# A change to a kernel

A Trainium2 kernel in raw Bass. Each change is traced through the code before it is run; then its result is given, and at the end why.

## The inputs

From the reference program:

~~~python
D_MODEL = 1024
BATCH = 1
SEQ = 256
DEPTH = 2
CHUNK = 64
Q_BLOCK = 128
EPS = 1e-6
A_HEADS = 8
A_HEAD_DIM = 64
A_WIDTH = A_HEADS * A_HEAD_DIM
KV_LATENT = 128
IDX_HEADS = 8
IDX_DIM = 64
TOPK_MAX = 256
B_WIDTH = D_MODEL - A_WIDTH
B_GROUPS = 4
B_GROUP_DIM = B_WIDTH // B_GROUPS
SGU_CHUNK = 128
POOL_WINDOWS = (2, 4, 8, 16)
C_GROUPS = len(POOL_WINDOWS)
C_GROUP_DIM = D_MODEL // C_GROUPS
N_GROUPS = 4
EXPERTS_PER_GROUP = 8
N_EXPERTS = N_GROUPS * EXPERTS_PER_GROUP
TOP_K_IN_GROUP = 2
D_EXPERT = 256
IN_SIZES = (A_WIDTH, KV_LATENT, IDX_HEADS * IDX_DIM, IDX_DIM, IDX_HEADS, B_WIDTH, B_WIDTH)
D_IN = sum(IN_SIZES)
IN_OFFSETS = tuple(int(o) for o in np.cumsum(IN_SIZES)[:-1])
N_EVEN = (DEPTH + 1) // 2
N_ODD = DEPTH // 2
kernel_name = "hybrid_dsa_sgu_pool_hmoe_trunk"
_drawn_inputs = setup_inputs
def setup_inputs(seed: int = 0) -> dict:
    key = jax.random.key(seed)
    ks = iter(jax.random.split(key, 32))
    f32 = jnp.float32
    D = D_MODEL
    def nrm(shape, scale):
        return jax.random.normal(next(ks), shape, f32) * scale
    def gain(shape):
        return 1.0 + 0.02 * jax.random.normal(next(ks), shape, f32)
    return {
        "x": nrm((BATCH, SEQ, D), 1.0),
        "c": nrm((BATCH, D), 1.0),
        "w_mod": nrm((DEPTH, D, 6 * D), 0.5 * D ** -0.5),
        "b_mod": nrm((DEPTH, 6 * D), 0.02),
        "norm_mix": gain((DEPTH, D)),
        "norm_ffn": gain((DEPTH, D)),
        "w_in": nrm((N_EVEN, D, D_IN), D ** -0.5),
        "kv_norm": gain((N_EVEN, KV_LATENT)),
        "w_kv_up": nrm((N_EVEN, KV_LATENT, 2 * A_HEAD_DIM), KV_LATENT ** -0.5),
        "sgu_norm": gain((N_EVEN, B_WIDTH)),
        "w_s": nrm((N_EVEN, B_GROUPS, SGU_CHUNK, SGU_CHUNK), SGU_CHUNK ** -0.5),
        "b_s": gain((N_EVEN, B_GROUPS, SGU_CHUNK)),
        "w_o": nrm((N_EVEN, D, D), D ** -0.5),
        "w_pool": nrm((N_ODD, C_GROUPS, C_GROUP_DIM, C_GROUP_DIM), C_GROUP_DIM ** -0.5),
        "pool_scale": gain((N_ODD, D)),
        "w_gr": nrm((DEPTH, D, N_GROUPS), D ** -0.5),
        "b_gr": nrm((DEPTH, N_GROUPS), 0.01),
        "w_er": nrm((DEPTH, D, N_EXPERTS), D ** -0.5),
        "b_er": nrm((DEPTH, N_EXPERTS), 0.01),
        "w_gate": nrm((DEPTH, N_EXPERTS, D, D_EXPERT), D ** -0.5),
        "w_up": nrm((DEPTH, N_EXPERTS, D, D_EXPERT), D ** -0.5),
        "w_down": nrm((DEPTH, N_EXPERTS, D_EXPERT, D), D_EXPERT ** -0.5),
        "norm_out": gain((D,)),
    }
def setup_inputs(seed=0):
    import zlib
    import numpy as np
    out = dict(_drawn_inputs(seed))
    spreads = {}
    factors = {'norm_mix': 3.066,
     'norm_ffn': 4.151,
     'kv_norm': 8.0,
     'sgu_norm': 8.0,
     'b_s': 7.337,
     'pool_scale': 5.902,
     'b_gr': 5.43,
     'b_er': 6.461,
     'norm_out': 2.812}
    for name, (base, spread) in spreads.items():
        noise = np.random.default_rng([zlib.crc32(name.encode()), seed]).standard_normal(out[name].shape)
        drawn = base * np.exp(spread * noise) if base else spread * noise
        out[name] = __import__('jax').numpy.asarray(drawn.astype(out[name].dtype))
    for name, factor in factors.items():
        out[name] = (out[name] * factor).astype(out[name].dtype)
    return out
~~~

## The kernel

This version passes the check below. Parts that the changes do not touch are left out, as marked.

~~~python
from contextlib import ExitStack
import concourse.bass as bass
from concourse import mybir
F32 = mybir.dt.float32
F32R = mybir.dt.float32r
I32 = mybir.dt.int32
ALU = mybir.AluOpType
ACT = mybir.ActivationFunctionType
AX = mybir.AxisListType.X
P = 128
EPS = 1e-6
CHUNK = 64
# ... lines 13 to 16 left out
def trunk(nc, x, c, w_mod, b_mod, norm_mix, norm_ffn, w_in, kv_norm, w_kv_up, sgu_norm, w_s, b_s, w_o,
          w_pool, pool_scale, w_gr, b_gr, w_er, b_er, w_gate, w_up, w_down, norm_out, out):
    T, D = x.shape[1:]
    L, NE, _, FE = w_gate.shape
    NG = w_gr.shape[2]
    EG = NE // NG
    TT, KT, FT = T // P, D // P, FE // P
    H, HD = 8, 64
    LAT = kv_norm.shape[1]
    HALF = 512
    SLOTS = 2 * T
    WIN = 64
    PASSES = T // WIN
    PADDED = SLOTS + WIN
# ... lines 31 to 35 left out
    with ExitStack() as ctx:
# ... lines 37 to 40 left out
        CH = 4
        XS = 4
        ring = sb("ring", [P, CH * KT * HALF])
        dn_w = sb("dn_w", [P, 2, FT, D])
        UT = 2
        UN = KT // UT
# ... lines 47 to 51 left out
        gates = sb("gates", [P, 4, D])
        arena = sb("arena", [P, 11520])
        ident = sb("ident", [P, P])
        ones = sb("ones", [P, P])
        before = sb("before", [P, P])
        slot_no = sb("slot_no", [P, SLOTS])
        rows = sb("rows", [9, D])
        row_sel = sb("row_sel", [9, 6, P])
# ... lines 60 to 67 left out
        cs = sb("cs", [P, 3, KT])
# ... lines 69 to 80 left out
        def chunk_at(n):
            s = (n % CH) * KT * HALF
            return ring[:, s:s + KT * HALF].rearrange("p (k n) -> p k n", k=KT)
        def gu_at(s):
            return ring[:, s * KT * HALF:(s + 1) * KT * HALF].rearrange("p (w k f) -> p w k f", w=2, k=KT)
        def ar(a, n, **kw):
            v = arena[:, a:a + n]
            if kw:
                names = " ".join(kw)
                v = v.rearrange(f"p ({names} z) -> p {names} z", **kw)
            return v
# ... lines 92 to 99 left out
        csb = ar(7168, 1024, k=8)
        score, keep, dist = ar(8192, 512, t=2), ar(8704, 512, t=2), ar(9216, 512, t=2)
        bsb, wsT = ar(9728, 512, g=4), ar(10240, 512, g=4)
        kiT, kT, v2 = ar(10752, 256), ar(11008, 256), ar(11264, 256, t=2)
# ... lines 104 to 110 stand in the diff
        gu = xnf[0:WIN, 1024:2048].rearrange("p (b n) -> p b n", b=2)
        hflat = hT[:, :, :].rearrange("p k t -> p (k t)")
        th = hflat[0:WIN, 0:512].rearrange("p (b f) -> p b f", b=2)
        gl = hflat[0:WIN, 512:1024].rearrange("p (b f) -> p b f", b=2)
        act_s = hflat[:, 1024:1536].rearrange("p (b t f) -> p b t f", b=2, t=FT)
# ... lines 116 to 140 stand in the diff
            chunk_done acc_ready wpool_in mod_kept col_done col_kept ab_ready
            square_sum mean_sq inv_rms xn_ready xT_done hT_act hT_dve x_ready
            ws_turned wsT_copied wsT_ready gain_row gain_ready
            qi_done qi_kept kv_sq kv_ms kv_inv wkv_ready kv_ready kt_turned kiT_ready kvnT_ready
            kup_done kup_kept q_done q_kept v_done v_kept v_poly v_tanh ln_ms ln_inv vln_ready
            u_done u_kept u_poly u_tanh u_ready score_done score_relu score_added
            att_done att_shift att_exp att_ready p_turned pT_ready pv_done cat_act cat_dve
# ... lines 148 to 154 stand in the diff
        dn_in = [[sem(f"dn_in{l}_{i}") for i in range(2)] for l in range(L)]
        E = [{n: sem(f"{n}{l}") for n in ("xw_part1", "xw_ready", "part1_ready", "parts_ready", "unit_done", "part2_kept",
                                          "gu_ready", "gu_tanh", "gl_ready", "act_ready", "act_turned", "actT_ready",
                                          "down_done", "y_act", "y_dve", "y_last_act", "y_last_dve")} for l in range(L)]
# ... lines 159 to 165 stand in the diff
        def _(sp):
            sp.dma_start(cs[:, 0, :], c.rearrange("b (p k) -> p (b k)", p=P)).then_inc(S["c_in"], 16)
# ... lines 168 to 176 stand in the diff
                    a = v * D + (what % 2) * HALF
                    sp.dma_start(dst, w_mod[l].rearrange("(p k) n -> p k n", k=KT)[:, :, a:a + HALF]).then_inc(arrived, 16)
# ... lines 179 to 181 left out
                elif what == "kv":
                    sp.dma_start(dst[:, :, 0:LAT], win_in[:, :, KV0:KV0 + LAT]).then_inc(arrived, 16)
                    sp.dma_start(dst[:, :, LAT:LAT + 72], win_in[:, :, KI0:KI0 + 72]).then_inc(arrived, 16)
# ... lines 185 to 190 stand in the diff
                                 ).then_inc(gu_in[l][s], 16)
            def down(l, b, e):
                sp.dma_start(dn_w[:, b], w_down[l][bass.ds(e, 1)].rearrange("o (p t) d -> p (o t) d", t=FT)
# ... lines 194 to 210 stand in the diff
                with sp.Fori(1, groups) as i:
                    for b in range(XS):
                        e = expert_at(i * XS + (b - 2))
                        sp.wait_ge(E[l]["down_done"], i * XS + (b - 3))
                        down(l, b % 2, e)
# ... lines 216 to 224 stand in the diff
            sp.wait_ge(S["out_stored"], 16 * TT)
        @block.gpsimd
        def _(pool):
            own = 0
            def done(ins):
                nonlocal own
                own += 1
                ins.then_inc(S["pool_own"], 1)
                pool.wait_ge(S["pool_own"], own)
# ... lines 234 to 239 left out
            def power(n):
                pool.wait_ge(S["mean_sq"], n + 1)
                pool.tensor_tensor(stat[:, 4:6], stat[:, 2:4], mhalf[:], ALU.pow).then_inc(S["inv_rms"], 1)
# ... lines 243 to 279 left out
            pool.wait_ge(S["kv_ms"], 1)
# ... lines 281 to 291 stand in the diff
            def arrived(key):
                n = chunk_no[key]
                pe.wait_ge(chunk_in[n % CH], arrivals(n))
# ... lines 295 to 297 left out
            def mod_chunk(m):
                vec, half = mods[m // 2], m % 2
                w = arrived(("mod", m))
                if m >= 2:
                    pe.wait_ge(S["mod_kept"], m - 1)
                    before_it = mods[(m - 2) // 2]
                    if m % 2 and before_it in columns:
                        pe.wait_ge(S["col_kept"], columns.index(before_it) + 1)
                if m == 7:
                    pe.wait_ge(S["pT_ready"], 6)
                wide = vec in GATE
                o = bank[m % 2][:, :] if wide else bank[m % 2][0:1, :]
                if vec in ROW_BIAS:
# ... lines 311 to 322 stand in the diff
                pe.wait_ge(S["mod_kept"], 2 * mods.index(vec) + 2)
# ... lines 324 to 326 left out
                ins.then_inc(S["col_done"], 1)
            def mod_run(ms):
                waiting = None
                for m in ms:
                    mod_chunk(m)
                    if waiting is not None:
                        column(waiting)
                        waiting = None
                    if m % 2 and mods[m // 2] in columns:
                        waiting = columns.index(mods[m // 2])
                if waiting is not None:
                    column(waiting)
# ... lines 339 to 464 left out
            for half in range(2):
                w = arrived(("out", half))
                for t in range(TT):
                    for k in range(KT):
# ... lines 469 to 477 stand in the diff
                    for k in range(KT):
# ... lines 479 to 486 stand in the diff
                pe.matmul(b[:, NE:2 * NE], ones[:], a0, start=True, stop=False)
                pe.matmul(b[:, NE:2 * NE], before[:], a1, start=False, stop=True)
                pe.matmul(b[:, 224:224 + NE], ones[:], a0, start=True, stop=False)
                pe.matmul(b[:, 224:224 + NE], ones[:], a1, start=False, stop=True)
                pe.matmul(b[0:NE, 64:64 + P], a0, ones[:], start=True, stop=False)
# ... lines 492 to 499 stand in the diff
                        pe.wait_ge(S["xg_dve" if k % 2 else "xg_act"], 4 * l + (k - 4) // 2 + 1)
# ... lines 501 to 505 left out
                for s in range(4):
                    for t in range(TT):
                        a = (s % 2) * T + t * P
# ... lines 509 to 522 stand in the diff
                def unit(j, b, u):
# ... lines 524 to 527 left out
                    pe.wait_ge(e["parts_ready"], j * UN + (u + 1))
# ... lines 529 to 539 left out
                def down(j, b, loaded, quarter):
                    if quarter == 0:
                        pe.wait_ge(dn_in[l][b % 2], loaded)
                        pe.wait_ge(e["actT_ready"], j + 1)
                        if not isinstance(j, int) or j >= 2:
                            pe.wait_ge(e["y_act"], j - 1)
                            pe.wait_ge(e["y_dve"], j - 1)
                    for k in (2 * quarter, 2 * quarter + 1):
                        for t in range(FT):
                            ins = pe.matmul(bank[4 + 2 * (b % 2) + k // 4][:, (k % 4) * WIN:(k % 4 + 1) * WIN],
                                            dn_w[:, b % 2, t, k * P:(k + 1) * P], actT[:, b % 2, t, :],
                                            start=(t == 0), stop=(t == FT - 1))
                    if quarter == 3:
                        ins.then_inc(e["down_done"], 1)
                def group(i):
                    for b in range(XS):
# ... lines 556 to 568 left out
                        if not first:
                            down(*last, loaded, 2)
# ... lines 571 to 577 stand in the diff
                turn_act(groups * XS - 1, XS - 1)
                for quarter in range(4):
                    down(groups * XS - 1, XS - 1, groups * (8 * XS), quarter)
# ... lines 581 to 586 stand in the diff
                            pe.wait_ge(S["ysl_dve" if half else "ysl_act"], 4 * l + s - 1)
# ... lines 588 to 590 left out
                        ins.then_inc(S["y_turned"], 1)
                for s in range(4):
                    pe.wait_ge(S["ysl_act"], 4 * l + s + 1)
                    pe.wait_ge(S["ysl_dve"], 4 * l + s + 1)
                    for half in range(2):
                        for t in range(TT):
                            ins = pe.matmul(bank[4 + 2 * half + t][:, :], combT[:, s, t * P:(t + 1) * P],
                                            ysl[:, s, half * HALF:(half + 1) * HALF], start=(s == 0), stop=(s == 3))
                            if s == 3:
# ... lines 600 to 606 stand in the diff
                pe.wait_ge(S["pool_ready"], g + 1)
                for t in range(TT):
                    for i in range(2):
                        ins = pe.matmul(bank[4 + 2 * (g // 2) + t][:, (g % 2) * 256:(g % 2 + 1) * 256],
# ... lines 611 to 616 stand in the diff
            for half in range(2):
                ins = pe.matmul(bank[2 + half][:, :], row_sel[:, 5, :], rows[:, half * HALF:(half + 1) * HALF],
                                start=True, stop=True)
            ins.then_inc(S["row_done"], 1)
        @block.scalar
        def _(act):
            def mod_run(ms):
                for m in ms:
                    vec, half = mods[m // 2], m % 2
                    act.wait_ge(S["chunk_done"], chunk_no["mod", m] + 1)
                    at = slice(half * HALF, (half + 1) * HALF)
                    if vec in GATE:
                        act.copy(gates[:, GATE[vec], at], bank[m % 2][:, :]).then_inc(S["mod_kept"], 1)
                    else:
                        act.copy(gates[0:1, 3, at], bank[m % 2][0:1, :]).then_inc(S["mod_kept"], 1)
                        if half:
                            v = columns.index(vec)
                            act.wait_ge(S["col_done"], v + 1)
                            act.copy(raw_col[:, v, :], bank[1][:, 0:KT]).then_inc(S["col_kept"], 1)
# ... lines 636 to 643 left out
            def modulated(n, l, which, dst):
                act.wait_ge(S["ab_ready"], n + 1)
                for k in range(4):
                    act.wait_ge(S["xT_done"], 4 * n + k // 2 + 1)
                    act.activation(dst[:, k, :], bank[2 + k // 2][:, (k % 2) * T:(k % 2 + 1) * T], ACT.Identity,
                                   scale=ab[:, l, which, k:k + 1], bias=ab[:, l, which + 1, k:k + 1]).then_inc(S["hT_act"], 1)
# ... lines 650 to 725 left out
            def keep_heads(t):
                act.wait_ge(S["pv_done"], 2 * t + 1)
                act.copy(catT[0:HD, 0:4, t * P:(t + 1) * P], bank[3][0:HD, :].rearrange("p (k q) -> p k q", k=4)
# ... lines 729 to 744 stand in the diff
                                   scale=ab[:, l, 2, k:k + 1], bias=ab[:, l, 3, k:k + 1]).then_inc(S["xg_act"], 1)
# ... lines 746 to 753 stand in the diff
                    start = act.value_load(win_i[0:1, bass.ds(j, 1)], min_val=0, max_val=SLOTS)
                    if not isinstance(j, int) or j >= 2:
                        act.wait_ge(e["unit_done"], j * UN - UN)
                    act.copy(xw[:, b % 2, :, 0, :], xgT[:, :, bass.ds(start, WIN)]).then_inc(e["xw_part1"], 1)
                def first_parts(j, b, u, loaded):
                    if u == 0:
                        act.wait_ge(gu_in[l][xslot(b)], loaded)
                    if not isinstance(j, int) or j * UN + u >= 2:
                        act.wait_ge(e["unit_done"], j * UN + (u - 1))
                    act.copy(parts[:, u % 2, 0].rearrange("p k (w f) -> p w k f", w=2), gu_at(xslot(b))[:, :, UT * u:UT * u + UT, :]
                             ).then_inc(e["part1_ready"], 1)
                def keep_part2(j, b):
                    act.wait_ge(e["unit_done"], j * UN + UN)
# ... lines 767 to 805 left out
                act.wait_ge(S["xg_act"], 4 * (l + 1))
                act.wait_ge(S["xg_dve"], 4 * (l + 1))
                groups = act.value_load(grp_i[0:1, l:l + 1], min_val=0, max_val=(PASSES - 1) * NE // XS) + NE // XS
# ... lines 809 to 816 left out
            def combine(l):
                for s in range(4):
                    act.wait_ge(S["y_turned"], 8 * l + 2 * s + 1)
# ... lines 820 to 828 stand in the diff
            squares(4)
        @block.vector
        def _(dve):
            own = 0
            def done(ins):
                nonlocal own
                own += 1
                ins.then_inc(S["dve_own"], 1)
                dve.wait_ge(S["dve_own"], own)
            tt, ts, stt = dve.tensor_tensor, dve.tensor_scalar, dve.scalar_tensor_tensor
            def normed(n, write=True):
                dve.wait_ge(S["square_sum"], n + 1)
                ts(stat[:, 2:4], stat[:, 0:2], 1.0 / D, EPS, ALU.mult, ALU.add).then_inc(S["mean_sq"], 1)
# ... lines 842 to 846 left out
            def scale_shift(n, l, which):
# ... lines 848 to 858 left out
                dve.wait_ge(S["ab_ready"], n + 1)
            def modulated(n, l, which, dst):
                for k in range(4, KT):
                    dve.wait_ge(S["xT_done"], 4 * n + k // 2 + 1)
                    ts(dst[:, k, :], bank[2 + k // 2][:, (k % 2) * T:(k % 2 + 1) * T], ab[:, l, which, k:k + 1],
                       ab[:, l, which + 1, k:k + 1], ALU.mult, ALU.add).then_inc(S["hT_dve"], 1)
            def residual(gate, parts, tmp):
                for n, (t, half, b, ready, value) in enumerate(parts):
                    dve.wait_ge(ready, value)
                    at = slice(half * HALF, (half + 1) * HALF)
                    y = tmp[:, (n % 2) * HALF:(n % 2 + 1) * HALF]
                    done(tt(y, bank[b][:, :], gates[:, gate, at], ALU.mult))
                    ins = tt(x_res[:, t, at], x_res[:, t, at], y, ALU.add)
                    if n < 3:
                        done(ins)
                ins.then_inc(S["x_ready"], 1)
# ... lines 875 to 888 stand in the diff
            done(stt(cs[:, 1, :], cs[:, 1, :], 1.0, cs[:, 0, :], ALU.add, ALU.mult))
            done(ts(cs[:, 2, :], cs[:, 1, :], 0.5, None, ALU.mult))
            dve.tensor_copy(csb, cs[:, 2, :].unsqueeze(2).to_broadcast([P, KT, P])).then_inc(S["csb_ready"], 1)
            normed(0)
            add_up(range(0, 4))
            dve.wait_ge(S["early_in"], 16 * EARLY)
            scale_shift(0, 0, 0)
            modulated(0, 0, 0, hT)
            dve.wait_ge(S["kv_sq"], 1)
            ts(stat[:, 8:10], stat[:, 6:8], 1.0 / LAT, EPS, ALU.mult, ALU.add).then_inc(S["kv_ms"], 1)
# ... lines 899 to 909 left out
            ts(kvnT, bank[5][:, T:2 * T], kvg[:, 0:1], None, ALU.mult).then_inc(S["kvnT_ready"], 1)
# ... lines 911 to 992 left out
            stt(flat(uT), flat(usq), 1.0, flat(uT), ALU.add, ALU.mult).then_inc(S["u_ready"], 1)
            dve.wait_ge(S["u_ready"], 1)
            dve.wait_ge(S["sgu_done"], 1)
            for g in range(4):
                src = bank[3 + g // 2][:, (g % 2) * T:(g % 2 + 1) * T].rearrange("p (n i) -> p n i", n=2)
                ins = stt(catT[:, 4 + g, :].rearrange("p (n i) -> p n i", n=2), src, sgug[:, g:g + 1],
                          bsb[:, g, :].unsqueeze(1).to_broadcast([P, 2, P]), ALU.mult, ALU.add)
            done(ins)
            stt(catT[:, 4:8, :], catT[:, 4:8, :], 0.5, uT, ALU.mult, ALU.mult).then_inc(S["bT_ready"], 1)
            shift(2), divide(1), shift(3), divide(2), shift(4), keep_heads(0), divide(3), shift(5), divide(4), divide(5)
            keep_heads(1)
            add_up(range(6, 8))
# ... lines 1005 to 1011 stand in the diff
                done(tt(eq, src, wide, ALU.is_equal))
                done(tt(eq, eq, rank[:, 8 - n:8].unsqueeze(1).to_broadcast([P, TT, n]), ALU.mult))
# ... lines 1014 to 1024 stand in the diff
                for t in range(TT):
                    ins = tt(lg[:, t, :], bank[6][:, t * 64:t * 64 + RCOLS], broute[:, l, :], ALU.add)
# ... lines 1027 to 1029 left out
                tt(v3(74, NG), lg[:, :, 0:NG], gmax.unsqueeze(2).to_broadcast([P, TT, NG]), ALU.subtract).then_inc(S["g_shift"], 1)
# ... lines 1031 to 1041 left out
                tt(rt_dd, m2, m1, ALU.subtract).then_inc(S["e_pair_in"], 1)
                for oh, a in ((oh1, asg1), (oh2, asg2)):
                    for t in range(TT):
                        ins = tt(a[:, t].rearrange("p (g e) -> p g e", g=NG), ohg[:, t, :].unsqueeze(2).to_broadcast([P, NG, EG]),
# ... lines 1046 to 1053 stand in the diff
                dve.wait_ge(S["e_pair"], l + 1)
                g1, g2 = rt[:, 266:268], rt[:, 268:270]
# ... lines 1056 to 1060 left out
                dve.tensor_copy(tot[0:NE, :], bank[7][0:NE, 64:64 + P]).then_inc(S["tot_ready"], 1)
# ... lines 1062 to 1091 left out
                    ins = ts(shifts[:, p:p + 1], shifts[:, 0:1], -float(WIN * p), None, ALU.add)
                done(ins)
# ... lines 1094 to 1114 stand in the diff
                    start = dve.value_load(win_i[0:1, bass.ds(j, 1)], min_val=0, max_val=SLOTS)
                    dve.wait_ge(e["xw_part1"], j + 1)
                    tt(xw[:, b % 2, :, 1, :], xgT[:, :, bass.ds(start, WIN)], xw[:, b % 2, :, 0, :].bitcast(F32), ALU.subtract
                       ).then_inc(e["xw_ready"], 1)
                def second_parts(j, b, u):
                    dve.wait_ge(e["part1_ready"], j * UN + (u + 1))
                    first, second = (parts[:, u % 2, h].rearrange("p k (w f) -> p w k f", w=2) for h in range(2))
                    tt(second, gu_at(xslot(b))[:, :, UT * u:UT * u + UT, :], first.bitcast(F32), ALU.subtract
                       ).then_inc(e["parts_ready"], 1)
                def add_parts(j, b):
# ... lines 1125 to 1127 left out
                    tt(gu[:, b % 2, :], bank[b % 2][0:WIN, :], part2[:, b % 2, :], ALU.add).then_inc(e["gu_ready"], 1)
# ... lines 1129 to 1162 left out
                dve.wait_ge(S["xg_act"], 4 * (l + 1))
                dve.wait_ge(S["xg_dve"], 4 * (l + 1))
                dve.wait_ge(S["lg_done"], l + 1)
                groups = dve.value_load(grp_i[0:1, l:l + 1], min_val=0, max_val=(PASSES - 1) * NE // XS) + NE // XS
# ... lines 1167 to 1173 left out
            def combine(l):
                for s in range(4):
# ... lines 1176 to 1185 stand in the diff
            dve.memset(hp[:, :, 0:PAD], 0.0)
# ... lines 1187 to 1189 left out
            dve.wait_ge(S["hT_act"], 12)
            dve.wait_ge(S["hT_dve"], 12)
            src, dst = hp, sA
            for g in range(4):
# ... lines 1194 to 1198 left out
                for i in range(2):
                    done(tt(y[:, i, 0:win - 1], y[:, i, 0:win - 1], edge[:, 0:win - 1], ALU.mult))
# ... lines 1201 to 1207 stand in the diff
            normed(4, write=False)
            dve.wait_ge(S["row_done"], 2)
            for t in range(TT):
                for half in range(2):
                    at = slice(half * HALF, (half + 1) * HALF)
                    ins = stt(xn[:, t, at], x_res[:, t, at], stat[:, 4 + t:5 + t], bank[2 + half][:, :], ALU.mult, ALU.mult)
                ins.then_inc(S["out_ready"], 1)
# ... lines 1215 to 1230 left out
~~~

## The check

Each version is built for the chip and then run in the instruction-level simulator with its race detector on. The run must end, and the outputs must be finite and agree with the reference within bounds. A version can fail by a data race, a semaphore race, a deadlock, NaN or inf, wrong values, a read of memory that it has not written, or a refusal by the build. The simulator fills memory that was never written with NaN and refuses most reads of bytes that still belong to an earlier tile.

## Change 1, to the kernel above

~~~diff
--- before.py
+++ after.py
@@ -104,7 +104,7 @@
         att1 = hT[:, :, :].rearrange("p k t -> p (k t)").rearrange("p (h s) -> p h s", h=8)
         xnf = xn[:, :, :].rearrange("p a b -> p (a b)")
         catT = xnf.rearrange("p (k t) -> p k t", k=8)
-        xgT, yT, combT = ar(0, KT * PADDED, k=8), ar(5120, KT * PADDED, k=8), ar(10496, 1024, s=4)
+        xgT, yT, combT = ar(0, KT * PADDED, k=8), ar(4608, KT * PADDED, k=8), ar(10496, 1024, s=4)
         sel, comb, pick = ar(5120, 1024, t=2), ar(6144, 1024, t=2), ar(8192, 1024, t=2)
         ysl = ar(0, 4096, s=4)
         part2 = xnf[0:WIN, 0:1024].rearrange("p (b n) -> p b n", b=2)
@@ -116,25 +116,25 @@
         actT = hflat[:, 1536:1792].rearrange("p (b t s) -> p b t s", b=2, t=FT)
         PAD = 16
         hp, sA, sB = ar(0, 2176, k=8), ar(2176, 2176, k=8), ar(4352, 2176, k=8)
-        wpool = ar(7552, 2048).rearrange("p (g t n) -> p g t n", g=4, t=2)
+        wpool = dn_w[:, 0].rearrange("p t d -> p (t d)").rearrange("p (g t n) -> p g t n", g=4, t=2)
         def v3(a, n):
             return rt[:, a:a + TT * n].rearrange("p (t n) -> p t n", t=TT)
         rt_gd, rt_ge, rt_dd, rt_q, rt_m = rt[:, 74:82], rt[:, 82:90], rt[:, 260:262], rt[:, 262:264], rt[:, 110:112]
         asg1, asg2, asg, tot = v3(270, NE), v3(334, NE), v3(398, NE), rt[:, 526:526 + P]
         bank = [ctx.enter_context(nc.psum_tensor(f"bank{i}", [P, 512], F32)) for i in range(8)]
         mods = [(l, v) for l in range(L) for v in range(6)]
-        PE_ONLY = (4, 5)
         plan = [("mod", m) for m in range(4)] + [("in", "qi"), ("in", "kv"), ("in", "q"), ("in", "v"), ("in", "u")]
         plan += [("mod", 4), ("mod", 5), ("out", 0), ("out", 1)] + [("mod", m) for m in range(6, 24)]
+        FIRST = plan.index(("mod", 12))
         chunk_no = {key: n for n, key in enumerate(plan)}
         chunk_dmas = [2 if key == ("in", "kv") else 1 for key in plan]
         def arrivals(n):
             return 16 * sum(chunk_dmas[i] for i in range(n % CH, n + 1, CH))
-        on_pe = {m: KT if m in PE_ONLY else KT // 2 for m in range(2 * len(mods))}
-        shared = [m for m in on_pe if on_pe[m] < KT]
-        def acc_at(m):
-            return gates[:, 2, (m % 2) * HALF:(m % 2 + 1) * HALF] if m < 16 else ar(9472 + (m % 2) * HALF, HALF)
         GATE = {(0, 2): 0, (0, 5): 1, (1, 2): 2, (1, 5): 3}
+        def on_pe(m):
+            return KT if m in PE_ONLY else 3
+        PE_ONLY = (4, 5)
+        shared = [m for m in range(2 * len(mods)) if m not in PE_ONLY]
         columns = [v for v in mods if v not in GATE]
         ROW_BIAS = {(0, 2): 0, (0, 5): 1, (1, 2): 2, (1, 5): 3, (1, 0): 7, (1, 1): 8}
         names = """c_in x_in early_in small_in late_in consts c_tanh csb_ready
@@ -148,7 +148,7 @@
             mix_done sgu_done bT_ready
             lg_done g_shift e_group e_pair_in e_pair asg_ready tot_done tot_ready off_done
             sel_ready comb_ready xg_done xg_act xg_dve win_ready comb_turned combT_ready
-            row_done row_kept pool_ready y_turned ysl_act ysl_dve out_ready out_stored dve_own pool_own""".split()
+            row_done pool_ready y_turned ysl_act ysl_dve out_ready out_stored dve_own pool_own""".split()
         S = {n: sem(n) for n in names}
         chunk_in = [sem(f"chunk_in{i}") for i in range(CH)]
         gu_in = [[sem(f"gu_in{l}_{i}") for i in range(XS)] for l in range(L)]
@@ -159,7 +159,7 @@
         def head_at(place):
             return 2 * (place % (H // 2)) + place // (H // 2)
         def xslot(j):
-            return (len(plan) + j) % XS
+            return (FIRST + j) % XS
         EARLY, SMALL, LATE = 4, 14, 4 * L
         block = ctx.enter_context(nc.Block())
         @block.sync
@@ -168,9 +168,8 @@
             for t in range(TT):
                 sp.dma_start(x_res[:, t, :], x[0, t * P:(t + 1) * P, :]).then_inc(S["x_in"], 16)
             win_in = w_in[0].rearrange("(p k) n -> p k n", k=KT)
-            for n, (kind, what) in enumerate(plan):
-                if n >= CH:
-                    sp.wait_ge(S["chunk_done"], n - CH + 1)
+            def chunk(n):
+                kind, what = plan[n]
                 dst, arrived = chunk_at(n), chunk_in[n % CH]
                 if kind == "mod":
                     l, v = mods[what // 2]
@@ -185,6 +184,10 @@
                 else:
                     a = {"qi": QI0, "q": Q0, "v": V0, "u": U0}[what]
                     sp.dma_start(dst, win_in[:, :, a:a + HALF]).then_inc(arrived, 16)
+            for n in range(FIRST):
+                if n >= CH:
+                    sp.wait_ge(S["chunk_done"], n - CH + 1)
+                chunk(n)
             def gate_up(l, s, e):
                 for w, src in enumerate((w_gate, w_up)):
                     sp.dma_start(gu_at(s)[:, w], src[l][bass.ds(e, 1)].rearrange("o (p k) f -> p (o k) f", k=KT)
@@ -194,17 +197,13 @@
                              ).then_inc(dn_in[l][b], 16)
             def expert_at(j):
                 return sp.value_load(eid_i[0:1, bass.ds(j, 1)], min_val=0, max_val=NE - 1)
-            groups = None
             for l in range(L):
                 for j in range(XS):
-                    if l == 0:
-                        sp.wait_ge(S["chunk_done"], len(plan) - CH + 1 + j)
-                    else:
-                        sp.wait_ge(E[l - 1]["parts_ready"], groups * (XS * UN) + UN * (j + 1 - XS))
+                    sp.wait_ge(S["chunk_done"], (FIRST, len(plan))[l] - CH + 1 + j)
                     gate_up(l, xslot(j), j)
+                    if l == 1 and j == 2:
+                        sp.wait_ge(S["mix_done"], 10)
                     if j >= 2:
-                        if l > 0:
-                            sp.wait_ge(E[l - 1]["down_done"], groups * XS - 3 + j)
                         down(l, j % 2, j - 2)
                 sp.wait_ge(S["win_ready"], l + 1)
                 groups = sp.value_load(grp_i[0:1, l:l + 1], min_val=0, max_val=(PASSES - 1) * NE // XS) + NE // XS
@@ -216,9 +215,20 @@
                         e = expert_at(i * XS + b)
                         sp.wait_ge(E[l]["parts_ready"], i * (XS * UN) + UN * (b + 1 - XS))
                         gate_up(l, xslot(b), e)
-                for b in range(2):
-                    sp.wait_ge(E[l]["down_done"], groups * XS - 3 + b)
-                    down(l, b, NE - 2 + b)
+                sp.wait_ge(E[l]["down_done"], groups * XS - 3)
+                down(l, 0, NE - 2)
+                sp.wait_ge(E[l]["down_done"], groups * XS - 2)
+                down(l, 1, NE - 1)
+                if l == 0:
+                    for n in range(FIRST, len(plan)):
+                        if n < FIRST + XS:
+                            sp.wait_ge(E[l]["parts_ready"], groups * (XS * UN) + UN * (n - FIRST + 1 - XS))
+                        else:
+                            sp.wait_ge(S["chunk_done"], n - CH + 1)
+                        chunk(n)
+                        if n == FIRST + 1:
+                            sp.wait_ge(E[l]["down_done"], groups * XS - 1)
+                            sp.dma_start(wpool, w_pool[0].rearrange("g (t p) n -> p g t n", p=P)).then_inc(S["wpool_in"], 16)
             sp.wait_ge(S["out_ready"], TT)
             for t in range(TT):
                 sp.dma_start(out[0, t * P:(t + 1) * P, :], xn[:, t, :]).then_inc(S["out_stored"], 16)
@@ -281,11 +291,7 @@
             pool.tensor_tensor(stat[:, 10:12], stat[:, 8:10], mhalf[:], ALU.pow).then_inc(S["kv_inv"], 1)
             pool.wait_ge(S["ln_ms"], 1)
             pool.tensor_tensor(stat[:, 18:20], stat[:, 16:18], mhalf[:], ALU.pow).then_inc(S["ln_inv"], 1)
-            power(1)
-            pool.wait_ge(S["ysl_act"], 4)
-            pool.wait_ge(S["ysl_dve"], 4)
-            pool.dma_start(wpool, w_pool[0].rearrange("g (t p) n -> p g t n", p=P)).then_inc(S["wpool_in"], 16)
-            for n in range(2, 5):
+            for n in range(1, 5):
                 power(n)
         @block.tensor
         def _(pe):
@@ -311,12 +317,14 @@
                     r = ROW_BIAS[vec]
                     pe.matmul(o, row_sel[:, r, :] if wide else ident[0:9, r:r + 1],
                               rows[:, half * HALF:(half + 1) * HALF], start=True, stop=False)
-                for k in range(on_pe[m]):
+                if m == 16:
+                    pe.wait_ge(S["csb_ready"], 2)
+                for k in range(on_pe(m)):
                     ins = pe.matmul(o, csb[:, k, :] if wide else cs[:, 2, k:k + 1], w[:, k, :],
                                     start=(k == 0 and vec not in ROW_BIAS), stop=(k == KT - 1))
                 if m in shared:
                     pe.wait_ge(S["acc_ready"], shared.index(m) + 1)
-                    ins = pe.matmul(o, ones[:] if wide else ones[:, 0:1], acc_at(m), start=False, stop=True)
+                    ins = pe.matmul(o, ones[:] if wide else ones[:, 0:1], w[:, KT - 1, :], start=False, stop=True)
                 ins.then_inc(S["chunk_done"], 1)
             def column(v):
                 vec = columns[v]
@@ -469,9 +477,11 @@
                         ins = pe.matmul(bank[(3, 4, 6, 7)[2 * half + t]][:, :], catT[:, k, t * P:(t + 1) * P], w[:, k, :],
                                         start=(k == 0), stop=(k == KT - 1))
                     ins.then_inc(S["mix_done"] if t == 0 else S["chunk_done"], 1)
-            mod_run(range(6, 10))
             def route(l):
+                m = 6 + 12 * l
+                mod_run(range(m, m + 2))
                 turn(2 * l + 1)
+                mod_run(range(m + 2, m + 4))
                 hT_ready(2 * l + 2)
                 pe.wait_ge(S["late_in"], 16 * LATE)
                 for t in range(TT):
@@ -479,8 +489,7 @@
                         ins = pe.matmul(bank[6][:, t * 64:t * 64 + RCOLS], hT[:, k, t * P:(t + 1) * P], wroute[:, l, k, :],
                                         start=(k == 0), stop=(k == KT - 1))
                 ins.then_inc(S["lg_done"], 1)
-                if l == 0:
-                    mod_run(range(10, 14))
+                mod_run(range(m + 4, m + 6))
                 pe.wait_ge(S["asg_ready"], l + 1)
                 b, a0, a1 = bank[7], asg[:, 0, :], asg[:, 1, :]
                 pe.matmul(b[:, 0:NE], before[:], a0, start=True, stop=True)
@@ -492,8 +501,6 @@
                 pe.matmul(b[0:NE, 64:64 + P], a1, ones[:], start=False, stop=True).then_inc(S["tot_done"], 1)
                 pe.wait_ge(S["tot_ready"], l + 1)
                 pe.matmul(b[:, 192:192 + NE], tot[0:NE, :], before[0:NE, 0:NE], start=True, stop=True).then_inc(S["off_done"], 1)
-                if l == 0:
-                    mod_run(range(14, 18))
                 pe.wait_ge(S["sel_ready"], l + 1)
                 for k in range(KT):
                     if k >= 4:
@@ -509,14 +516,6 @@
                         ins = pe.transpose(bank[6 + s // 2][:, a:a + P], comb[:, t, s * P:(s + 1) * P], ident[:])
                     if s % 2:
                         ins.then_inc(S["comb_turned"], 1)
-                if l == 0:
-                    mod_run(range(18, 24))
-                    pe.wait_ge(S["xg_act"], 4)
-                    for half in range(2):
-                        ins = pe.matmul(bank[2 + 2 * half][:, :], row_sel[:, 4, :], rows[:, half * HALF:(half + 1) * HALF],
-                                        start=True, stop=True)
-                    ins.then_inc(S["row_done"], 1)
-                    pe.wait_ge(S["row_kept"], 1)
                 pe.wait_ge(S["combT_ready"], 2 * l + 2)
             def experts(l):
                 e = E[l]
@@ -571,7 +570,7 @@
                             down(*last, loaded, 3)
                 pe.wait_ge(S["win_ready"], l + 1)
                 groups = pe.value_load(grp_i[0:1, l:l + 1], min_val=0, max_val=(PASSES - 1) * NE // XS) + NE // XS
-                pe.wait_ge(S["mod_kept"], 24)
+                pe.wait_ge(S["mod_kept"], 12 * (l + 1))
                 group(0)
                 with pe.Fori(1, groups) as i:
                     group(i)
@@ -581,6 +580,8 @@
             def combine(l):
                 pe.wait_ge(E[l]["y_last_act"], 1)
                 pe.wait_ge(E[l]["y_last_dve"], 1)
+                pe.wait_ge(S["mod_kept"], 14 if l == 0 else 24)
+                pe.wait_ge(S["col_kept"], 5 if l == 0 else 8)
                 for s in range(4):
                     for half in range(2):
                         if s >= 2:
@@ -600,7 +601,9 @@
                                 ins.then_inc(S["mix_done"], 1)
             route(0)
             experts(0)
+            mod_run(range(12, 14))
             combine(0)
+            mod_run(range(14, 16))
             turn(2, natural=True)
             pe.wait_ge(S["wpool_in"], 16)
             for g in range(4):
@@ -611,6 +614,13 @@
                                         hT[:, 2 * g + i, t * P:(t + 1) * P], wpool[:, g, i, :], start=(i == 0), stop=(i == 1))
                     if g % 2:
                         ins.then_inc(S["mix_done"], 1)
+            mod_run(range(16, 18))
+            pe.wait_ge(S["hT_act"], 12)
+            pe.wait_ge(S["hT_dve"], 12)
+            for half in range(2):
+                ins = pe.matmul(bank[2 + half][:, :], row_sel[:, 4, :], rows[:, half * HALF:(half + 1) * HALF],
+                                start=True, stop=True)
+            ins.then_inc(S["row_done"], 1)
             route(1)
             experts(1)
             combine(1)
@@ -729,16 +739,17 @@
                          ).then_inc(S["cat_act"], 1)
             exps(0), exps(1), mod_run(range(4, 6)), keep_p(0), keep_p(1), exps(2), keep_heads(0), exps(3), keep_p(2)
             exps(4), keep_p(3), exps(5), keep_p(4), keep_p(5), keep_heads(1)
-            mod_run(range(6, 10))
             def route(l):
+                m = 6 + 12 * l
+                mod_run(range(m, m + 2))
                 squares(2 * l + 1)
+                mod_run(range(m + 2, m + 4))
                 modulated(2 * l + 1, l, 2, hT)
                 act.wait_ge(S["g_shift"], l + 1)
                 act.activation(rt_ge, rt_gd, ACT.Exp).then_inc(S["e_group"], 1)
                 act.wait_ge(S["e_pair_in"], l + 1)
                 act.activation(rt_q, rt_dd, ACT.Exp).then_inc(S["e_pair"], 1)
-                if l == 0:
-                    mod_run(range(10, 18))
+                mod_run(range(m + 4, m + 6))
                 for k in range(0, KT, 2):
                     act.wait_ge(S["xg_done"], KT * l + k + 1)
                     act.activation(xgT[:, k, 0:SLOTS], bank[2 + k % 4][:, :], ACT.Identity,
@@ -746,8 +757,6 @@
                 for i in range(2):
                     act.wait_ge(S["comb_turned"], 2 * l + i + 1)
                     act.copy(flat(combT[:, 2 * i:2 * i + 2, :]), bank[6 + i][:, :]).then_inc(S["combT_ready"], 1)
-                if l == 0:
-                    mod_run(range(18, 24))
             def experts(l):
                 e = E[l]
                 def window(j, b):
@@ -820,9 +829,12 @@
                     act.copy(ysl[:, s, 0:HALF], bank[2 * (s % 2)][:, :]).then_inc(S["ysl_act"], 1)
             route(0)
             experts(0)
+            mod_run(range(12, 14))
             combine(0)
             squares(2)
+            mod_run(range(14, 16))
             modulated(2, 1, 0, hp[:, :, PAD:PAD + T])
+            mod_run(range(16, 18))
             route(1)
             experts(1)
             combine(1)
@@ -875,14 +887,13 @@
                 dve.wait_ge(S["x_ready"], {0: 1, 1: 2, 2: 3, 3: 4}[gate])
             def add_up(ms):
                 for m in ms:
-                    n, acc = chunk_no["mod", m], acc_at(m)
+                    n = chunk_no["mod", m]
                     dve.wait_ge(chunk_in[n % CH], arrivals(n))
-                    if shared.index(m) >= 2:
-                        dve.wait_ge(S["chunk_done"], chunk_no["mod", shared[shared.index(m) - 2]] + 1)
-                    for k in range(on_pe[m], KT):
-                        w, c = chunk_at(n)[:, k, :], cs[:, 2, k:k + 1]
-                        ins = ts(acc, w, c, None, ALU.mult) if k == on_pe[m] else stt(acc, w, c, acc, ALU.mult, ALU.add)
-                        if k < KT - 1:
+                    w = chunk_at(n)
+                    done(ts(w[:, KT - 1, :], w[:, KT - 1, :], cs[:, 2, KT - 1:KT], None, ALU.mult))
+                    for k in range(on_pe(m), KT - 1):
+                        ins = stt(w[:, KT - 1, :], w[:, k, :], cs[:, 2, k:k + 1], w[:, KT - 1, :], ALU.mult, ALU.add)
+                        if k < KT - 2:
                             done(ins)
                     ins.then_inc(S["acc_ready"], 1)
             dve.wait_ge(S["c_tanh"], 1)
@@ -1005,7 +1016,6 @@
             wo = [chunk_no["out", half] + 1 for half in range(2)]
             residual(0, [(0, 0, 3, S["mix_done"], 1), (1, 0, 4, S["chunk_done"], wo[0]),
                          (0, 1, 6, S["mix_done"], 2), (1, 1, 7, S["chunk_done"], wo[1])], hflat)
-            add_up(range(8, 10))
             def first_max(oh, src, mx, eq, n):
                 done(dve.tensor_reduce(mx, src, AX, ALU.max))
                 wide = mx.unsqueeze(2).to_broadcast([P, TT, n])
@@ -1014,11 +1024,14 @@
                 done(dve.tensor_reduce(rt_m, eq, AX, ALU.max))
                 done(tt(oh, eq, rt_m.unsqueeze(2).to_broadcast([P, TT, n]), ALU.is_equal))
             def route(l):
+                m = 6 + 12 * l
+                if l == 1:
+                    add_up(range(m, m + 2))
                 normed(2 * l + 1)
+                add_up(range(m + 2, m + 4))
                 scale_shift(2 * l + 1, l, 2)
                 modulated(2 * l + 1, l, 2, hT)
-                if l == 0:
-                    add_up(range(10, 12))
+                add_up(range(m + 4, m + 6))
                 dve.wait_ge(S["lg_done"], l + 1)
                 dve.wait_ge(S["late_in"], 16 * LATE)
                 lg = v3(0, RCOLS)
@@ -1046,8 +1059,6 @@
                                  oh[:, t, :].unsqueeze(1).to_broadcast([P, NG, EG]), ALU.mult)
                 done(ins)
                 tt(asg[:], asg1, asg2, ALU.add).then_inc(S["asg_ready"], 1)
-                if l == 0:
-                    add_up(range(12, 14))
                 dve.wait_ge(S["e_group"], l + 1)
                 done(dve.tensor_reduce(rt[:, 90:92], v3(82, NG), AX, ALU.add))
                 done(dve.reciprocal(pg, rt[:, 90:92]))
@@ -1094,21 +1105,11 @@
                 for p in range(PASSES):
                     ts(win_i[0:1, p * NE:(p + 1) * NE], off[0:1, :], shifts[0:1, p:p + 1], float(SLOTS), ALU.add, ALU.min)
                 ts(grp_i[0:1, l:l + 1], shifts[0:1, 0:1], NE / XS / WIN, None, ALU.mult).then_inc(S["win_ready"], 1)
-                if l == 0:
-                    add_up(range(14, 18))
                 dve.memset(xgT[:, :, SLOTS:PADDED], 0.0)
                 for k in range(1, KT, 2):
                     dve.wait_ge(S["xg_done"], KT * l + k + 1)
                     ts(xgT[:, k, 0:SLOTS], bank[2 + k % 4][:, :], ab[:, l, 2, k:k + 1], ab[:, l, 3, k:k + 1],
                        ALU.mult, ALU.add).then_inc(S["xg_dve"], 1)
-                if l == 0:
-                    add_up(range(18, 24))
-                    dve.wait_ge(S["mod_kept"], 24)
-                    dve.wait_ge(S["row_done"], 1)
-                    for half in range(2):
-                        at = slice(half * HALF, (half + 1) * HALF)
-                        ins = tt(gates[:, 2, at], gates[:, 2, at], bank[2 + 2 * half][:, :], ALU.mult)
-                    ins.then_inc(S["row_kept"], 1)
             def experts(l):
                 e = E[l]
                 def window(j, b):
@@ -1176,10 +1177,14 @@
                     dve.wait_ge(S["y_turned"], 8 * l + 2 * s + 2)
                     dve.tensor_copy(ysl[:, s, HALF:D], bank[2 * (s % 2) + 1][:, :]).then_inc(S["ysl_dve"], 1)
                 n = (2, 10)[l]
+                if l == 0:
+                    add_up(range(14, 16))
                 residual((1, 3)[l], [(i % 2, i // 2, 4 + i, S["mix_done"], n + i + 1) for i in range(4)], hflat)
             route(0)
             experts(0)
+            add_up(range(12, 14))
             combine(0)
+            dve.tensor_copy(csb, cs[:, 2, :].unsqueeze(2).to_broadcast([P, KT, P])).then_inc(S["csb_ready"], 1)
             normed(2)
             scale_shift(2, 1, 0)
             done(dve.reciprocal(edge[:], edge[:]))
@@ -1201,7 +1206,14 @@
                 tt(hT[:, 2 * g:2 * g + 2, 0:win - 1], y[:, :, 0:win - 1], h[:, :, 0:win - 1], ALU.subtract
                    ).then_inc(S["pool_ready"], 1)
                 src, dst = dst, (sB if g % 2 == 0 else sA)
-            residual(2, [(i % 2, i // 2, 4 + i, S["mix_done"], 6 + i + 1) for i in range(4)], ar(6528, 1024))
+            add_up(range(16, 18))
+            dve.wait_ge(S["mod_kept"], 18)
+            dve.wait_ge(S["row_done"], 1)
+            for half in range(2):
+                at = slice(half * HALF, (half + 1) * HALF)
+                ins = tt(gates[:, 2, at], gates[:, 2, at], bank[2 + half][:, :], ALU.mult)
+            done(ins)
+            residual(2, [(i % 2, i // 2, 4 + i, S["mix_done"], 6 + i + 1) for i in range(4)], ar(8192, 1024))
             route(1)
             experts(1)
             combine(1)
~~~

### Trace

1. The diff, in order.
   - `yT` moves from arena 5120 to 4608. `wpool` moves from the arena to `dn_w[:, 0]`. `FIRST` is new, `acc_at` goes, and `on_pe` becomes a function giving 3 or 8. `row_kept` goes.
   - `xslot` is based on `FIRST`. The sync queue loads chunks below `FIRST` early, and the rest plus `wpool` after layer 0's experts, with new waits for layer 1's prefetch.
   - Pool loses the `wpool` DMA.
   - PE gets a `csb_ready` 2 wait, an accumulator in `w[:, KT-1]`, split `mod_run` calls, a moved row matmul (banks 2 and 3), and `mod_kept`/`col_kept` waits.
   - ACT's `mod_run` calls are split the same way.
   - DVE's `add_up` sums in the ring slot; its calls move, `csb` is rewritten, the gate product moves, and `residual(2)` uses arena 8192.

2. Arena. `KT * PADDED` is 8*576 = 4608, so `xgT` is 0..4608 and `yT` 4608..9216, adjacent without overlap. `combT` starts at 10496. `sel` is 5120..6144, `comb` 6144..7168, `pick` 8192..9216, `csb` 7168..8192. `sel`, `comb` and `pick` lay under the old `yT` too; PE reads `sel` and `comb` before any down product. Views on lines 92 to 99 are left out, and no printed line keeps 4608..5120 live through an expert phase.

3. Chunk numbers. mod 0..3 are 0..3, five "in" chunks 4..8, mod 4, 5 are 9, 10, out 11, 12, mod 6 is 13, so mod 12 is 19: `FIRST` = 19, `len(plan)` = 31. Both are 3 mod 4, so `xslot` gives 3, 0, 1, 2 for either layer. Layer 0's prefetch j waits `chunk_done` 16+j, which is chunk 15+j finished, slots 3, 0, 1, 2. Layer 1 waits 28+j, chunk 27+j, same slots.

4. Could chunk 19 overwrite expert weights still being read? The wait is `parts_ready >= groups*16 - 12`, rising by 4 to `groups*16` at n = 22. Unit b of the last group reaches `(groups-1)*16 + 4*(b+1)`, the same numbers. `second_parts` follows `part1_ready` from ACT, so both readers are finished. From n = 23 the wait is `n - 3`, the finish of chunk n-4.

5. `wpool`: `dn_w[:, 0]` is FT*D = 2048 per partition, matching 4*2*256. The last even unit is `groups*4 - 2`, finished at count `groups*4 - 1`, the value waited. Its reuse by `down(1, 0, 0)` waits `mix_done` 10: out gives 2, `combine(0)` 4, pooling 4, total 10. The last comes from the final pooling matmul, and the Trainium skill states that matmuls complete in program order. `down(1, 1, 1)` follows waits on `chunk_done` 30 and 31, long after layer 0's downs.

6. Does `add_up` race with PE on one chunk? PE reads `w[:, 0..2]`; DVE first scales `w[:, 7]`, with `done`, then adds k = 3, 4, 5, 6, each but the last with `done`. The last increments `acc_ready`. PE reads `w[:, KT-1]` only after `acc_ready >= shared.index(m)+1`. Eight terms are covered: 0..2, 3..6, 7. `shared` lacks 4 and 5, and calls run 0..3, 6..7, 8..9, 10..11, 12..13, 14..15, 16..17, 18..23: in index order. The slot is reloaded after `chunk_done`, hence after both.

7. Route(0) order. PE: mod 6, 7, turn, mod 8, 9, logits, mod 10, 11. `add_up(6, 8)` stands before route. ACT copies 6 and 7, then squares, which frees `normed(1)`; then DVE sums 8, 9 and `scale_shift` finds its columns. Mod 11 waits `mod_kept` 10 (mod 9), not mod 10, so ACT may sit at `e_pair_in` while PE goes on to the assignment matmuls. Chunks 17 and 18 need `chunk_done` 14 and 15, mods 6 and 7. No cycle appears. Route(1): chunk 30 needs `chunk_done` 27, mod 19, which finishes before turn(3).

8. Removed waits: PE lost `xg_act` 4 and `row_kept` before experts(0). `combT_ready` follows ACT's `xg` copies. For DVE's reads of banks 3 and 5, the unit waits `parts_ready`, which DVE issues after those reads. Banks 0 and 1 are covered by `mod_kept` 12, where mod 11 itself waited `col_kept` 4.

9. Mods 12, 13 after experts(0) write banks 0 and 1. The last `down` waited `actT_ready` for the last unit, whose chain starts with ACT's `keep_part2` and then DVE's `add_parts` reading the bank; DVE took the previous unit earlier. `combine(0)` then waits `mod_kept` 14 and `col_kept` 5 (columns (0,0), (0,1), (0,3), (0,4), (1,0)), so ACT has drained bank 1. Mods 14 and 15 follow PE's waits on all `ysl` copies. ACT runs `squares(2)` first; that needs `residual(1)`, fed by PE's combine, which precedes mod 14. `add_up(14, 16)` stands before the residual, and chunks 21 and 22 need only layer-0 progress.

10. `csb` was destroyed by `yT`. DVE rewrites it after `residual(1)`, whose `mix_done` waits follow PE's reads of `yT` and the `y_last` waits. PE waits `csb_ready` 2 at m = 16. `hp`, `sA`, `sB` end at 6528, and the new scratch 8192..9216 is clear of `csb`; route(1) leaves 7168..8192 alone until mods 22 and 23 have read it.

11. Row matmul in banks 2 and 3: PE waits `hT_act` and `hT_dve` 12, which is 4 per call for n = 0, 1, 2, so `modulated(2)` has read the banks. DVE waits `row_done` 1 and `mod_kept` 18 before scaling `gates[:, 2]`, one PSUM input each, then `done`. Turn(3) rewrites those banks after `normed(3)`. The final `row_done` is 2, as its wait asks.

12. `gates[0:1, 3]` is reused for columns; ACT waits `col_done` before continuing, and gate 3 is written at mods 22, 23, last. `gates[:, 2]` is no longer an accumulator and is first written by mods 16, 17.

13. Forecast: no fault was found on any traced path. The riskiest new access is the `wpool` DMA into `dn_w[:, 0]`, closed by `E[l]["down_done"], groups * XS - 1` before it and `mix_done` 10 after it. What remains uncertain sits in left-out lines.

Verdict before the run: it passes the check (chance of passing: 87 in 100).

### Result

The version passed the check.

## Why change 1 passed

A near version failed with a data race:

~~~text
PsumBankConflict: PSUM bank conflict (core 0): Activation READ(bank1) and the earlier PE WRITE(bank1) both use PSUM bank 1, partitions 0-31, and nothing orders them: the earlier instruction is PE instruction #1541 and engine Activation is only synchronized with PE instructions through #1533.
Prior Instruction I-1748 :  PE Matmult out=[dt.float32@bank1_set+384:[[512, 128], [1, 128]]] in=[dt.float32@ident_set:[[128, 128], [1, 128]], dt.float32@arena_set+8640:[[11520, 128], [1, 128]]] start_tensor_calc=True stop_tensor_calc=True is_transpose=True tile_size=(128, 128) tile_position=(0, 0)  update:S[y_turned]++1
[cut]
~~~

From that version to this one (the hunks that bear on the fault; 12 others are left out):

~~~diff
--- before.py
+++ after.py
@@ -593,4 +581,6 @@
                 pe.wait_ge(E[l]["y_last_act"], 1)
                 pe.wait_ge(E[l]["y_last_dve"], 1)
+                pe.wait_ge(S["mod_kept"], 14 if l == 0 else 24)
+                pe.wait_ge(S["col_kept"], 5 if l == 0 else 8)
                 for s in range(4):
                     for half in range(2):
~~~

The weakest place is `mod_run(range(12, 14))` directly before `combine(0)` on PE. Mod 13 completes column (1, 0), and ACT still has to run `act.copy(raw_col[:, v, :], bank[1][:, 0:KT])` when PE reaches the turns of `yT`, which write banks 0 to 3. `pe.wait_ge(S["col_kept"], 5 if l == 0 else 8)` holds PE: columns (0,0), (0,1), (0,3), (0,4), (1,0) make 5.

The near version lacks this wait and the `mod_kept` wait beside it. Its message names an Activation read of bank 1 against PE #1541, a transpose that updates `y_turned`. Its source, arena 8640, is `yT` at k = 7 (4608 + 7·576 = 8640), so s = 0, half 1. ACT knows PE only through #1533. With four transposes per half, #1541 is the eighth after it, so #1533 is likely the matmul that increments `col_done`, and the read is likely the `raw_col` copy.

`mod_kept` 14 alone would not help: `column` already waits `2 * mods.index(vec) + 2` = 14.

The rule is in the message and on the Trainium skill's PSUM page: two engines on one bank and quadrant need an order between them, whatever the address. By that page the near version's overlap would raise `PSUM_COLLISION` on a chip; not run.

The trace in hindsight. Step 9 decided it: it counted the five columns and closed bank 1 with `col_kept` 5 before `combine(0)`, the line the near version lacks. 

Step 13 named the `wpool` DMA as the riskiest access; its count of 10 for `mix_done` holds (2 + 4 + 4), but the near run points to bank 1.

Step 11's "Turn(3) rewrites those banks after normed(3)" rests on the body of `turn`, which is left out, as do parts of steps 2 and 10 on arena use. The pass settles these doubts for the simulator.

To carry over. When a `mod_run` is moved directly before PE work that reuses its PSUM banks, check that PE waits on the last copy out of each bank (`col_kept` here), since `mod_kept` covers only the earlier row copy.
